# A change to a kernel

A Trainium2 kernel in raw Bass. Each change is traced through the code before it is run; then its result is given, and at the end why.

## The inputs

From the reference program:

~~~python
D_MODEL = 1024
BATCH = 1
SEQ = 128
DEPTH = 2
DEC_BATCH = 1
DEC_SEQ = 128
PAST_LEN = 128
GRID_W = 64
NORM_EPS = 1e-6
MLA_HEADS = 4
MLA_NOPE = 128
MLA_ROPE = 64
MLA_V = 128
Q_LORA = 384
KV_LORA = 256
ROPE_BASE = 10000.0
MLA_SCALE = (MLA_NOPE + MLA_ROPE) ** -0.5
Q_BLOCK = 128
GDN_HEADS = 4
GDN_DK = 64
GDN_DV = 64
GDN_CONV = 3
GDN_CHUNK = 64
RWKV_HEADS = 4
RWKV_N = 64
RWKV_W_LORA = 64
RWKV_A_LORA = 64
RWKV_G_LORA = 128
RWKV_GN_EPS = 64e-5
N_EXPERTS = 64
TOP_K = 8
N_GROUPS = 8
TOPK_GROUPS = 4
D_EXPERT = 256
D_SHARED = 256
ROUTE_SCALE = 2.5
MOE_BLOCK = 128
MLA_W = MLA_HEADS * MLA_V
GDN_QK = GDN_HEADS * GDN_DK
GDN_W = GDN_HEADS * GDN_DV
RWKV_W = RWKV_HEADS * RWKV_N
MIX_W = MLA_W + GDN_W + RWKV_W
GDN_CONV_CH = 2 * GDN_QK + GDN_W
P_MLA = Q_LORA + KV_LORA + MLA_ROPE
P_GDN = GDN_CONV_CH + GDN_W + 4 * GDN_HEADS
P_RWKV = 3 * RWKV_W + 2 * RWKV_W_LORA + 2 * RWKV_A_LORA + RWKV_G_LORA
P_IN = P_MLA + P_GDN + P_RWKV
~~~

The reference program's inputs, by name, type and shape:

~~~text
x_prompt: float32 [1, 128, 1024]
x_sample: float32 [1, 128, 1024]
cache_mla_ckv: float32 [1, 2, 128, 256]
cache_mla_kpe: float32 [1, 2, 128, 64]
state_gdn: float32 [1, 2, 2, 4, 64, 64]
state_rwkv: float32 [1, 2, 2, 4, 64, 64]
c: float32 [1, 1024]
c_ctx: float32 [1024]
ada_w: float32 [2, 1024, 6144]
ada_b: float32 [2, 6144]
norm1: float32 [2, 1024]
w_in: float32 [2, 1024, 2896]
mla_q_norm: float32 [2, 384]
mla_w_uq: float32 [2, 384, 768]
mla_kv_norm: float32 [2, 256]
mla_w_ukv: float32 [2, 256, 1024]
gdn_conv: float32 [2, 3, 768]
gdn_a_log: float32 [2, 2, 4]
gdn_dt_bias: float32 [2, 2, 4]
gdn_norm: float32 [2, 64]
rwkv_mu_prev: float32 [2, 1152]
rwkv_mu_next: float32 [2, 1152]
rwkv_w0: float32 [2, 2, 256]
rwkv_w2: float32 [2, 2, 64, 256]
rwkv_a0: float32 [2, 2, 256]
rwkv_a2: float32 [2, 2, 64, 256]
rwkv_g2: float32 [2, 128, 256]
rwkv_k_k: float32 [2, 256]
rwkv_k_a: float32 [2, 256]
rwkv_r_k: float32 [2, 4, 64]
rwkv_gn_w: float32 [2, 256]
rwkv_gn_b: float32 [2, 256]
w_out: float32 [2, 1024, 1024]
norm2: float32 [2, 1024]
moe_router: float32 [2, 1024, 64]
moe_bias: float32 [2, 64]
moe_w_gu: float32 [2, 64, 1024, 512]
moe_w_down: float32 [2, 64, 256, 1024]
shared_w_gu: float32 [2, 1024, 512]
shared_w_down: float32 [2, 256, 1024]
norm_f: float32 [1024]
~~~

## The kernel

This version passes the check below. Parts that the changes do not touch are left out, as marked.

~~~python
from contextlib import ExitStack
import numpy as np
import concourse.bass as bass
from concourse import mybir
# ... lines 5 to 10 stand in the diff
AX = mybir.AxisListType.X
T = 128
D = 1024
KD = D // 128
# ... lines 15 to 41 left out
MORE = TOP_K * 2 * T // CAP
# ... lines 43 to 45 left out
NOWHERE = 2 * T
# ... lines 47 to 51 left out
for _n, _w in [("ident", 128), ("ones", 128), ("tri0", 128), ("tri1", 128), ("strict0", 128), ("strict1", 128),
               ("cen0", 128), ("cen1", 128), ("prev", 128), ("next", 128), ("half0", 1), ("half1", 1),
               ("cos", 64), ("sin", 64), ("before", 64), ("iota", 2 * T + CAP), ("index", 64)] + \
# ... lines 55 to 57 left out
def constants():
    p, f = np.arange(T)[:, None], np.arange(T)[None, :]
    c = {"ident": p == f, "ones": np.ones((T, T)), "tri0": p <= f, "tri1": p >= f, "strict0": p < f,
         "strict1": p > f, "cen0": (p <= f) * 1.0 - (p < T // 2), "cen1": (p >= f) * 1.0 - (p >= T // 2),
         "prev": p == f - 1, "next": p == f + 1, "half0": p < T // 2, "half1": p >= T // 2}
# ... lines 63 to 65 left out
    c["cos"] = np.stack([np.cos(ang)] * 2, 2).reshape(T, ROPE)
    c["sin"] = np.stack([-np.sin(ang), np.sin(ang)], 2).reshape(T, ROPE)
    i, j = np.arange(8)[:, None], np.arange(8)[None, :]
    c["iota"] = np.arange(2 * T + CAP)[None, :] + 0 * p
    c["index"] = 1 + np.arange(EXPERTS)[None, :] + 0 * p
    c["before"] = np.broadcast_to((j < i).reshape(1, 64), (T, 64))
    for k in range(LEVELS):
        L = 1 << k
        m = (p // (2 * L) == f // (2 * L)) & (p // L % 2 == 0) & (f // L % 2 == 1)
        for d, mask in enumerate((m, m.T)):
            c[f"level{k}_{d}"] = np.concatenate([mask[64 * b:64 * b + 64, 64 * b:64 * b + 64] for b in range(2)])
# ... lines 77 to 83 stand in the diff
def chunk_parts(l, c):
    return [(l, 1, q) for q in {1: [0], 2: [1], 3: [2, 3]}.get(c, [])]
# ... lines 86 to 93 left out
def solve_tiles(kind):
    both = [(g, b) for g in range(2) for b in range(2)]
    t = [(("T1", kind, g, b), "A") for g, b in both]
    for k in range(1, LEVELS):
        t += [(("X", kind, g, k, b), "V") for g, b in both]
# ... lines 99 to 102 left out
    t += [(("V", kind, g, b), "AV"[b]) for g, b in both]
    t += [(("W", kind, g, b), "V") for g, b in both]
    return t + [(("O", kind, 0), "V"), (("O", kind, 1), "V"), (("S", kind), "V")]
def plan(l):
    t = []
    t += [(("biasT",), "V"), (("ada", 0, 0), "A"), (("modT", 0, 0), "V")] * (l == 0)
    t += [(("h1", g, n), "VA"[g]) for g in range(2) for n in range(2)]
    turning = None
    for c in range(ZC):
        t += [(("z", c, g), "A") for g in range(2)]
        t += [(("modT",) + turning, "V")] if turning else []
# ... lines 114 to 122 left out
    t += [(("qT", k), "A") for k in range(2)] + [(("qpe", g), "V") for g in range(2)] + [(("half", l, 2, 0), "A")]
    t += [(("qpeT", g), "A") for g in range(2)]
    t += [(("kT", h), "A") for h in range(HEADS)] + [(("decay",), "V")]
    t += [(("v", b), "V") for b in range(3)] + [(("half", l, 2, 1), "V")]
# ... lines 127 to 133 stand in the diff
    t += [((s, g), "V") for g in range(2) for s in ("kk", "qk")] + [(("kS", 1), "V"), (("qS", 1), "V")]
    t += [(("half", l + 1, 0, 1), "V")] if ahead_parts(l) else []
    t += [((s, g), "A") for g in range(2) for s in ("wdT", "gdT")]
    t += [((s, g), "V") for g in range(2) for s in ("wpre", "apre")] + [(("rgate", g), "A") for g in range(2)]
    t += [(("modT", l + 1, 0), "V")] if ahead_parts(l) else []
# ... lines 139 to 141 left out
    for g in range(2):
        t += [(("cc", 1), "A"), (("S0T", 1), "V")] * g
        t += [((s, g, d, e), "V") for d in range(2) for s in ("PB", "PK") for e in range(2)]
    t += [(("RS", e), "A") for e in range(2)] + [(("R", 0), "A")] + [(("R", 1, e), "A") for e in range(2)]
    t += solve_tiles("rwkv")
    t += [(("mixT", g, n), "A") for g in range(2) for n in range(2)]
    t += [(("out", n, g), "V") for n in range(2) for g in range(2)]
# ... lines 149 to 154 stand in the diff
    def __init__(self):
        self.order, self.index, self.who, self.rank, self.start, self.used = [], [], [], [], [], []
        total, used = 0, {"V": 0, "A": 0}
# ... lines 158 to 175 left out
    def emptied(self, l, name):
        return self.rank[l][name]
def pieces(l):
    p = [("ada", 0, 0, q) for q in range(4)] * (l == 0)
    for c in range(ZC):
        p += [("w_in", c)] + [("ada",) + part for part in chunk_parts(l, c)]
    p += ["uq", "ukv"]
    spare = [("ada", l, 2, q) for q in range(4)] + [("ada",) + part for part in ahead_parts(l)]
# ... lines 184 to 196 left out
    before = [(a, b) for a in range(LAYERS) for b in range(3) if (a, b) < (la, j)]
# ... lines 198 to 201 left out
    earlier = [w for w, s in PIECES[l][:i] if s == PIECES[l][i][1]]
# ... lines 203 to 211 left out
def build(nc, a, consts, outs):
    tiles = Tiles()
    def shared_banks(l):
        early = [tiles.bank(l, ("route", g)) for g in range(2)]
        rest = [n for n in range(8) if n not in early + [tiles.bank(l, ("pos",))]]
        return rest[0:4] + early + rest[4:5]
    y_prompt, y_sample, new_ckv, new_kpe, new_gdn, new_rwkv = outs
    with ExitStack() as ctx:
        def sb(name, n, parts=128):
            return ctx.enter_context(nc.sbuf_tensor(name, [parts, n], F32))
        def sem(name):
            return ctx.enter_context(nc.semaphore(name))
        ring = [sb(f"ring{s}", 4096) for s in range(SLOTS)]
        W1 = sb("W1", 8192)
        PR = sb("PR", 7168)
        C = sb("consts", CW)
# ... lines 228 to 236 stand in the diff
            o, w = CONSTS[name]
# ... lines 238 to 244 left out
        def v3(ap, k):
            return ap.rearrange("p (k n) -> p k n", k=k)
        ident = cst("ident")
# ... lines 248 to 254 stand in the diff
                        ("k_a", 256), ("r_k", 256), ("gn_w", 256), ("gn_b", 256), ("bias", 64), ("a_log", 8),
# ... lines 256 to 286 left out
        mix3 = v3(PR[:, 0:5760], 3)
        conv_sq = [PR[:, 5760:6272], PR[:, 6272:6784]]
        conv_t = [[W1[:, o:o + CONV], W1[:, o + CONV:o + 2 * CONV]] for o in range(4160, 7232, 2 * CONV)]
        o = 0
        mla = {}
        for name, w in [("cqn", 768), ("ckvn", 768), ("kpe", 192), ("cqT", 768), ("ckvT", 768), ("kpeT", 384),
                        ("qpe", 512), ("kT", 1536), ("v", 1536)]:
            mla[name] = W1[:, o:o + w]
# ... lines 295 to 314 left out
        KRT = [work(g, 4096, 1024).rearrange("p (d q s t) -> p d q s t", d=2, q=2, s=2) for g in range(2)]
# ... lines 316 to 326 left out
        for g in range(2):
            o = 3584 * g
            nat.append({})
            for name, w in [("lw", 512), ("a", 512), ("kd", 512), ("Bf", 512), ("Kf", 512), ("gate", 256), ("kk", 256),
                            ("wdT", 512)]:
                nat[g][name] = PR[:, o:o + w]
# ... lines 333 to 344 left out
        R = {"gdn": gdn_R, "rwkv": rw_R}
# ... lines 346 to 353 stand in the diff
        rows_hi = v3(PR[:, 4096:5120].bitcast(BF16), 2)
        rows_mid = v3(PR[:, 5120:6144].bitcast(BF16), 2)
        rows_lo = v3(Z[:, 5120:6144].bitcast(BF16), 2)
# ... lines 357 to 363 stand in the diff
            o += w
        assert o <= 5120
        actT = [v3(moe[f"actT{i}"], 2) for i in range(2)]
# ... lines 367 to 376 stand in the diff
        xo = v3(PR[:, 4096:6144], 2)
        normf = HT[:, 0:D]
# ... lines 379 to 385 left out
        filled = sem("tile_filled")
        empty = {"V": sem("tile_emptied_v"), "A": sem("tile_emptied_a")}
# ... lines 388 to 397 left out
        mod_ready = sem("modulation_ready")
# ... lines 399 to 445 left out
        xT = {"A": sem("xT_ready_a"), "V": sem("xT_ready_v")}
# ... lines 447 to 449 left out
        t_full = sem("act_turned")
# ... lines 451 to 458 stand in the diff
        identb_ready = sem("identity_bf16_ready")
# ... lines 460 to 465 left out
        block = ctx.enter_context(nc.Block())
        @block.sync
        def _(sp):
# ... lines 469 to 479 left out
            for l in range(LAYERS):
                def piece(i, k, n, src):
# ... lines 482 to 485 left out
                    elif held:
                        sp.wait_ge(filled, tiles.filled(l, last_tile(held)))
                    dst = ring[slot][:, 0:k * n]
                    if len(src.shape) == 3:
                        sp.dma_start(v3(dst, k), src).then_inc(ring_in[slot], 16)
                    else:
                        dst = dst.rearrange("p (h k n) -> p h k n", h=2, k=k // 2)
                        for h in range(2):
                            sp.dma_start(dst[:, h, :, :], src[:, h, :, :]).then_inc(ring_in[slot], 16)
# ... lines 495 to 524 left out
                def main_pair(p, u, first):
                    for i in range(2):
                        s = 2 * u + i
                        if first:
                            if s < 3:
                                sp.wait_ge(filled, tiles.filled(l, last_tile([w for w, t in PIECES[l] if t == s][-1])))
# ... lines 531 to 588 left out
            for g, dst in enumerate((y_prompt, y_sample)):
                sp.wait_ge(y_ready, g + 1)
                sp.dma_start(dst[0], xo[:, g, :]).then_inc(y_out, 16)
# ... lines 592 to 595 left out
        def _(pe):
# ... lines 597 to 604 left out
            def need(l, name):
                pe.wait_ge(empty[tiles.who[l][name]], tiles.emptied(l, name))
# ... lines 607 to 615 left out
            for l in range(LAYERS):
# ... lines 617 to 656 left out
                def gate(w, q, h):
                    b = tile(l, ("gate", w, q, h))
                    for k in range(4):
                        last = mm(b[:, 128 * k:128 * k + 128],
                                  modT[:, l, 2 + 3 * w, 4 * h + k, q:q + 1].to_broadcast([128, T]), ident, True, True)
                    last.then_inc(filled, 1)
# ... lines 663 to 753 left out
                need(l, ("ckvT", 2))
# ... lines 755 to 773 left out
                need(l, ("qpeT", 1))
                need(l, ("v", 2))
                need(l, ("kT", 3))
# ... lines 777 to 784 left out
                for n, (g, h) in enumerate(ATTEND):
# ... lines 786 to 789 left out
                        last = pe.transpose(b[:, 128 * q:128 * q + 128], prob[h % 2][:, 128 * q:128 * q + 128], ident)
# ... lines 791 to 799 stand in the diff
                        last = mm(b[:, 0:128], pT[h % 2][:, q, :], vv[:, g + q, 128 * h:128 * h + 128],
# ... lines 801 to 804 left out
                def solve(ki):
# ... lines 806 to 821 left out
                    for k in range(1, LEVELS):
                        for g in range(2):
                            out = [tile(l, ("X", kind, g, k, b)) for b in range(2)]
                            pe.wait_ge(lm_ready, 2 * LEVELS * (2 * l + ki) + (2 * k + g + 1))
                            need(l, ("T1", kind, g, 1) if k == 1 else ("Y", kind, g, k - 1, 1))
                            blocks(out, Lm[k % 2][g], Tm[g])
                        for g in range(2):
                            if k < LEVELS - 1:
                                out = [tile(l, ("Y", kind, g, k, b)) for b in range(2)]
                                need(l, ("X", kind, g, k, 1))
                                if k > 1:
                                    need(l, ("YT", kind, g, k - 1, 0))
                                    need(l, ("YT", kind, g, k - 1, 1))
                                blocks(out, TT[g], XX[g])
                            out = [tile(l, ("YT", kind, g, k, b)) for b in range(2)]
                            if k == LEVELS - 1:
                                need(l, ("X", kind, g, k, 1))
# ... lines 839 to 853 left out
                        out = [tile(l, ("V", kind, g, d)) for d in range(2)]
# ... lines 855 to 938 left out
                b = tile(l, ("S", "gdn"))
# ... lines 940 to 965 left out
                for g in range(2):
# ... lines 967 to 981 left out
                    for d in range(2):
                        for name, src in (("PB", BT), ("PK", KTh)):
                            out = [tile(l, (name, g, d, e)) for e in range(2)]
                            for q in range(2):
                                for e in range(2):
                                    part = slice(64 * e, 64 * e + 64)
# ... lines 988 to 994 left out
                for q in range(2):
                    for d in range(2):
                        for e in range(2):
                            part = slice(64 * e, 64 * e + 64)
# ... lines 999 to 1011 left out
                for d in range(2):
                    for q in range(2):
                        for e in range(2):
                            part = slice(64 * e, 64 * e + 64)
# ... lines 1016 to 1025 left out
                for g in range(2):
                    b = tile(l, ("O", "rwkv", g))
                    need(l, ("W", "rwkv", g, 1))
# ... lines 1029 to 1035 left out
                b = tile(l, ("S", "rwkv"))
# ... lines 1037 to 1051 left out
                need(l, ("mixT", 1, 1))
                for n in range(2):
                    w = v3(piece(("w_out", n))[:, :], KD)
                    for g in range(2):
                        b = tile(l, ("out", n, g))
                        for k in range(KD):
                            last = mm(b, hT[:, k, 128 * g:128 * g + 128], w[:, k, :], k == 0, k == KD - 1)
                        last.then_inc(filled, 1)
                to_columns("h2", 3)
                need(l, ("h2", 0, 1))
                need(l, ("h2", 1, 1))
                w = v3(piece("router")[:, 0:KD * EXPERTS], KD)
                for g in range(2):
                    b = tile(l, ("route", g))
# ... lines 1066 to 1068 left out
                for g in range(2):
                    for n in range(2):
                        bk = tile(l, ("rows", g, n))
                        for k in range(4):
# ... lines 1073 to 1078 stand in the diff
                sh_banks = shared_banks(l)
                sums, xy, tb, gb = sh_banks[0:4], sh_banks[4:6], sh_banks[6], tiles.bank(l, ("pos",))
                gub = xy
                for g in range(2):
# ... lines 1083 to 1089 stand in the diff
                mm(bk[:, 64:128], cst("strict0"), chosen[:, 1, :], False, True)
                mm(bk[:, 128:192], cst("ones"), chosen[:, 0, :], True, False)
                mm(bk[:, 128:192], cst("ones"), chosen[:, 1, :], False, True).then_inc(filled, 1)
                assert order[0] == len(tiles.order[l])
                pe.wait_ge(down_in[3], l * DOWN_LAYER[3] + 16)
                for g in range(2):
# ... lines 1096 to 1098 left out
                    for f in range(2):
                        last = pe.transpose(P[:, tb, 128 * f:128 * f + 128], act_[g][:, 128 * f:128 * f + 128], ident)
                    last.then_inc(sh_turn, 1)
                    pe.wait_ge(sh_ready, l * 2 + (g + 1))
                    for n in range(2):
                        for f in range(2):
                            last = pe.matmul(P[:, sums[2 * g + n], :], actT[g][:, f, :],
# ... lines 1106 to 1108 left out
                need(l, ("pos",))
                base = l * PAIRS_LAYER
# ... lines 1111 to 1117 stand in the diff
                            for g in range(2):
                                last = pe.matmul(P[:, xy[k // 4], 128 * (k % 4):128 * (k % 4) + 128],
                                                 part[:, g, 128 * k:128 * k + 128], oh[i][:, g, :],
# ... lines 1121 to 1123 left out
                def gate_up(i, n, s0, loaded, free=None):
# ... lines 1125 to 1128 left out
                    if free is not None:
                        pe.wait_ge(act_done, free)
                    pe.wait_ge(w_ready, n + 1)
                    pe.nop().then_inc(narrow_turns, 1)
                    for k in range(KD):
                        for s in range(2):
                            last = pe.matmul(P[64 * s:64 * s + 64, gb, :], xe[i][:, k, 64 * s:64 * s + 64],
# ... lines 1136 to 1138 left out
                def turn(i, n, free=None):
                    pe.wait_ge(act_done, n + 1)
                    if free is not None:
                        pe.wait_ge(t_ready, free)
                    pe.nop().then_inc(narrow_turns, 1)
                    for f in range(2):
                        pe.transpose(P[:, tb, 128 * f:128 * f + 128], act_[i][:, 128 * f:128 * f + 128], ident)
                    for g in range(2):
                        last = mm(P[:, tb, 256 + 128 * g:384 + 128 * g], oh[i][:, g, :], identb, True, True)
                    last.then_inc(t_full, 1)
                def weigh(i, n):
                    for g in range(2):
                        last = pe.matmul(P[:, gb, 0:1], ow[i][:, g, :], cst("ones")[:, 0:1], start=g == 0, stop=g == 1,
                                         skip_group_check=True)
                    last.then_inc(w_full, 1)
                def down_proj(i, n, s0, loaded, free=None):
# ... lines 1155 to 1157 left out
                    if free is not None:
                        for eng in "AV":
                            pe.wait_ge(xT[eng], free)
                    pe.nop().then_inc(narrow_turns, 1)
                    for h in range(2):
                        for f in range(2):
                            for s in range(2):
                                last = pe.matmul(P[64 * s:64 * s + 64, xy[h], :], aeT[i][:, f, 64 * s:64 * s + 64],
# ... lines 1166 to 1168 left out
                def combine(i, n):
                    pe.wait_ge(lo_ready, 2 * n + 2)
# ... lines 1171 to 1177 stand in the diff
                def main_pair(p, u, it, first=False, final=False):
# ... lines 1179 to 1217 left out
                def no_more(n):
                    for sm_ in (xT_full, w_full, g_full, t_full, y_full, summed):
                        pe.nop().then_inc(sm_, n)
# ... lines 1221 to 1233 left out
        def _(act):
            def row(ap, l):
                return ap[l:l + 1, :].partition_broadcast(128)
            def f(l, name):
                act.wait_ge(filled, tiles.filled(l, name))
                return P[:, tiles.bank(l, name), :]
            def done(ins, name):
                assert tiles.rank[now[0]][name] == cnt[0] + 1 and tiles.who[now[0]][name] == "A", name
                cnt[0] += 1
                ins.then_inc(empty["A"], 1)
# ... lines 1244 to 1259 left out
            for l in range(LAYERS):
# ... lines 1261 to 1266 left out
                def norm(which, n):
                    for g in range(2):
                        if which:
                            act.wait_ge(empty["V"], tiles.emptied(l, ("out", 1, g)))
# ... lines 1271 to 1359 left out
                for blk in range(3):
                    name = ("ckvT", blk)
                    b = f(l, name)
                    act.activation(ckvT[:, :, 128 * blk:128 * blk + 128], v3(b[:, 0:256], 2), ACT.Copy)
                    done(act.activation(kpeT[:, 128 * blk:128 * blk + 128], b[0:64, 256:384], ACT.Copy), name)
                for q in CONVS[8:10]:
                    convolved(*q)
                for hp in range(2):
                    name = ("qT", hp)
                    done(act.activation(qT[:, 2 * hp:2 * hp + 2, :, :].rearrange("p h g t -> p (h g t)"), f(l, name),
                                        ACT.Copy), name)
# ... lines 1371 to 1378 left out
                for g in range(2):
                    name = ("qpeT", g)
                    done(act.activation(qpeT[:, g, :, :].rearrange("p h t -> p (h t)"), f(l, name)[0:64, :],
                                        ACT.Copy), name)
                for h in range(HEADS):
                    name = ("kT", h)
                    done(act.activation(kT[:, h, :], f(l, name)[:, 0:384], ACT.Copy), name)
                act.wait_ge(filled, tiles.filled(l, ("v", 2)))
# ... lines 1387 to 1393 left out
                def attend(n):
# ... lines 1395 to 1399 left out
                                         bias=sm["mx"][:, h:h + 1], scale=MLA_SCALE, accum_out=sm["sum"][:, h:h + 1])
# ... lines 1401 to 1415 stand in the diff
                    kind = KINDS[ki]
                    def take(dst, name):
                        done(act.activation(dst.rearrange("p d h n -> p (d h n)"), f(l, name)[dst_rows(name), :], ACT.Copy),
# ... lines 1419 to 1432 left out
                    for g in range(2):
                        name = ("V", kind, g, 0)
                        done(act.activation(VV[g][64:128, :, :], v3(f(l, name)[64:128, 0:256], HEADS), ACT.Copy), name)
                act.wait_ge(filled, tiles.filled(l, ("mla", 1, 3)))
# ... lines 1437 to 1442 left out
                for g in range(2):
                    for s in range(2):
                        name = ("qkT", g, s)
                        done(act.activation(qkT[g][:, s, :, :].rearrange("p h t -> p (h t)"), f(l, name)[0:64, :],
                                            ACT.Copy), name)
                act.wait_ge(gates_v, l * 4 + 4)
                act.wait_ge(empty["V"], tiles.emptied(l, ("decay",)))
# ... lines 1450 to 1503 left out
                for g in range(2):
                    for s in ("KTt", "RT", "BT", "KhT"):
                        name = (s, g)
                        b = f(l, name).rearrange("p (d q t) -> p d q t", d=2, q=2)
                        dst = {"KTt": KRT[g][:, :, :, 0, :], "RT": KRT[g][:, :, :, 1, :], "BT": BT[g], "KhT": KTh[g]}[s]
                        done(act.activation(dst, b, ACT.Copy), name)
                name = ("cc", 1)
                done(act.activation(sm["ecc"][:, 0:4], f(l, name)[:, 0:4], ACT.Exp), name)
                for e in range(2):
                    name = ("RS", e)
                    done(act.activation(rw_o[1].rearrange("p (q e n) -> p q e n", q=2, e=2)[:, :, e, :],
                                        v3(f(l, name)[:, 0:128], 2), ACT.Copy), name)
                name = ("R", 0)
                done(act.activation(nat[0]["lw"], f(l, name), ACT.Copy, scale=-1.0), name)
                for e in range(2):
                    name = ("R", 1, e)
                    done(act.activation(nat[1]["lw"].rearrange("p (r e n) -> p r e n", r=4, e=2)[:, :, e, :],
                                        v3(f(l, name)[:, 0:256], 4), ACT.Copy, scale=-1.0), name)
# ... lines 1522 to 1527 left out
                for g in range(2):
                    for n in range(2):
                        name = ("mixT", g, n)
                        done(act.activation(hT[:, 4 * n:4 * n + 4, 128 * g:128 * g + 128], v3(f(l, name), 4), ACT.Copy),
                             name)
                root_table()
                norm(1, l * 2 + 2)
                act.wait_ge(mod_ready, 2 * l + 2)
                columns(1)
                for g in range(2):
                    name = ("route", g)
                    done(act.activation(sm["scores"][:, 64 * g:64 * g + 64], f(l, name)[:, 0:EXPERTS], ACT.Sigmoid), name)
                for g in range(2):
                    for n in range(2):
                        name = ("rows", g, n)
# ... lines 1543 to 1548 stand in the diff
                for g in range(2):
                    act.wait_ge(sh_full, l * 2 + (g + 1))
                    act.activation(sg[g], P[:, gub[g], 0:FF], ACT.Silu).then_inc(sh_silu, 1)
                for g in range(2):
                    act.wait_ge(sh_turn, l * 2 + (g + 1))
                    act.activation(actT[g][:, :, :].rearrange("p f t -> p (f t)"), P[:, tb, 0:256], ACT.Copy
                                   ).then_inc(sh_ready, 1)
                base = l * PAIRS_LAYER
                xy, gb = sh_banks[4:6], tiles.bank(l, ("pos",))
                def x_half(i, n):
                    act.wait_ge(xT_full, n + 1)
                    act.activation(xe[i][:, 0:4, :], v3(P[:, xy[0], :], 4), ACT.Copy).then_inc(xT["A"], 1)
                def silu(i, n):
                    act.wait_ge(g_full, n + 1)
                    act.activation(sg[i], P[:, gb, 0:FF], ACT.Silu).then_inc(silu_e, 1)
                def turned(i, n):
                    act.wait_ge(t_full, n + 1)
                    act.activation(ohT[i], v3(P[:, tb, 256:512], 2), ACT.Copy)
                    act.activation(aeT[i], v3(P[:, tb, 0:256], 2), ACT.Copy).then_inc(t_ready, 1)
                def weights(i, n):
                    act.wait_ge(w_full, n + 1)
                    act.activation(slot_w[:, i:i + 1], P[:, gb, 0:1], ACT.Copy).then_inc(w_ready, 1)
                def y_parts(n):
# ... lines 1572 to 1580 stand in the diff
                    if not (final and u == 1):
                        x_half(1 - u, n + 1)
# ... lines 1583 to 1585 left out
                    y_parts(n)
# ... lines 1587 to 1596 left out
                def more_pair(j):
# ... lines 1598 to 1602 left out
                    y_parts(n)
                def no_more(n):
# ... lines 1605 to 1612 stand in the diff
                            more_pair(j0)
                        else:
# ... lines 1615 to 1623 left out
            for g in range(2):
                act.activation(PR[:, 0:D], x[:, g, :], ACT.Square, accum_out=sm["ss"][:, g:g + 1])
                act.drain()
            act.activation(sm["rs"][:, 0:2], sm["ss"][:, 0:2], ACT.Sqrt, bias=sm["eps"], scale=1.0 / D
                           ).then_inc(rs_ready, 1)
        @block.vector
        def _(dve):
            def f(l, name):
                dve.wait_ge(filled, tiles.filled(l, name))
                return P[:, tiles.bank(l, name), :]
            def done(ins, name):
                assert tiles.rank[now[0]][name] == cnt[0] + 1 and tiles.who[now[0]][name] == "V", name
                cnt[0] += 1
                ins.then_inc(empty["V"], 1)
            def tt(out, p, q, op):
                return dve.tensor_tensor(out, p, q, op)
# ... lines 1640 to 1650 left out
            for l in range(LAYERS):
# ... lines 1652 to 1668 left out
                def second_half(la, j):
                    name = ("half", la, j, 1)
                    dve.wait_ge(empty["A"], tiles.emptied(l, ("half", la, j, 0)))
                    done(tt(stage, stage, f(l, name), ALU.add), name)
                def take_ada(la, j):
# ... lines 1674 to 1688 left out
                    dve.nop().then_inc(mod_col if j == 0 else mod_ready, 1)
# ... lines 1690 to 1704 left out
                def neighbours(n):
                    g, c = CONVS[n]
                    zc = z[:, g, SHIFTED[c]:SHIFTED[c] + CONV]
                    if n >= 4:
                        dve.wait_ge(filled, tiles.filled(l, ("conv",) + CONVS[n - 4]))
# ... lines 1710 to 1718 left out
                dve.wait_ge(empty["A"], tiles.emptied(l, ("z", 2, 1)))
# ... lines 1720 to 1746 left out
                dve.wait_ge(empty["A"], tiles.emptied(l, ("z", 3, 1)))
# ... lines 1748 to 1778 left out
                dve.wait_ge(empty["A"], tiles.emptied(l, ("z", 4, 1)))
                for n in range(4, 8):
                    neighbours(n)
                dve.wait_ge(empty["A"], tiles.emptied(l, ("z", 5, 1)))
                for n in range(8, 10):
                    neighbours(n)
                for g in range(2):
# ... lines 1786 to 1792 left out
                    else:
# ... lines 1794 to 1796 left out
                        dst = rt[:, 0, 0:256].rearrange("p (h a s n) -> p (h a) s n", h=4, a=2, s=2)
# ... lines 1798 to 1836 left out
                def solve(ki):
# ... lines 1838 to 1840 left out
                    for g in range(2):
                        dve.wait_ge(lm_ready, 2 * LEVELS * (2 * l + ki) + (g + 1))
                        tt(v3(TT[g].rearrange("p d h n -> p (d h n)"), 8), many(eye, 8),
                           v3(Lm[0][g].rearrange("p d h n -> p (d h n)"), 8), ALU.subtract).then_inc(tt_ready, 1)
# ... lines 1845 to 1874 left out
                dve.wait_ge(filled, tiles.filled(l, ("mla", 1, 3)))
                for g in range(2):
                    dve.wait_ge(empty["A"], tiles.emptied(l, ("row", g, 1)))
# ... lines 1878 to 1996 left out
                for g in range(2):
                    if g:
                        name = ("S0T", g)
                        b = f(l, name)
                        dve.wait_ge(empty["A"], tiles.emptied(l, ("cc", g)))
# ... lines 2002 to 2014 left out
                for g in range(2):
# ... lines 2016 to 2029 left out
                    tt(o4, o4, wide(st8[g][:, 0:4], 64), ALU.subtract)
# ... lines 2031 to 2036 left out
                for g in range(2):
# ... lines 2038 to 2048 left out
                    tt(r[g], oacc, nat[g]["gate"], ALU.mult)
# ... lines 2050 to 2054 left out
                dve.nop().then_inc(state_ready, 1)
                for n in range(2):
# ... lines 2057 to 2063 stand in the diff
                normalise(l * 2 + 1, 1)
                for g in range(2):
                    scores = sm["scores"][:, 64 * g:64 * g + 64]
                    dve.wait_ge(empty["A"], tiles.emptied(l, ("route", g)))
# ... lines 2068 to 2078 left out
                    tt(v3(PR[:, 0:64], 8), many(grp, 8), wide(grp, 8), ALU.is_gt)
# ... lines 2080 to 2082 left out
                    tt(w64, w64, PR[:, 0:64], ALU.add)
# ... lines 2084 to 2106 left out
                for g in range(2):
                    dve.wait_ge(sh_silu, l * 2 + (g + 1))
                    tt(by_chunk(act_[g]), by_chunk_in(P[:, sh_banks[4 + g], FF:2 * FF]), by_chunk_in(sg[g]), ALU.mult
# ... lines 2110 to 2112 left out
                dve.scalar_tensor_tensor(out=moe["pos"], in0=bk[:, 0:128], scalar=1.0, in1=moe["chosen"], op0=ALU.add,
                                         op1=ALU.mult)
                done(dve.tensor_copy(moe["cnt"], bk[:, 128:192]), name)
                assert cnt[0] == max(r for n, r in tiles.rank[l].items() if tiles.who[l][n] == "V")
                dve.drain()
                dve.nop().then_inc(cnt_ready, 1)
                dve.tensor_scalar(moe["pos"], moe["pos"], -1.0, None, ALU.add)
                dve.drain()
                base = l * PAIRS_LAYER
                sums, xy, gb = sh_banks[0:4], sh_banks[4:6], tiles.bank(l, ("pos",))
# ... lines 2123 to 2131 left out
                def x_half(i, n):
                    dve.wait_ge(xT_full, n + 1)
                    dve.tensor_copy(xe[i][:, 4:8, :], v3(P[:, xy[1], :], 4)).then_inc(xT["V"], 1)
                def gated(i, n):
                    dve.wait_ge(silu_e, n + 1)
                    dve.scalar_tensor_tensor(out=by_chunk(act_[i]), in0=by_chunk_in(P[:, gb, FF:2 * FF]),
                                             scalar=slot_w[:, i:i + 1], in1=by_chunk_in(sg[i]), op0=ALU.mult,
                                             op1=ALU.mult).then_inc(act_done, 1)
# ... lines 2140 to 2149 stand in the diff
                    if not (final and u == 1):
                        x_half(1 - u, n + 1)
# ... lines 2152 to 2155 left out
                    y_parts(n)
# ... lines 2157 to 2167 left out
                def more_pair(j):
# ... lines 2169 to 2184 left out
                    y_parts(n)
                def no_more(n):
# ... lines 2187 to 2194 stand in the diff
                            more_pair(j0)
                        else:
# ... lines 2197 to 2204 left out
                dve.nop().then_inc(own_step, 1)
# ... lines 2206 to 2212 stand in the diff
                dve.nop().then_inc(x_done, 1)
# ... lines 2214 to 2219 left out
        def _(pool):
# ... lines 2221 to 2225 left out
            for l in range(LAYERS):
# ... lines 2227 to 2231 left out
                for ki, kind in enumerate(KINDS):
                    for k in range(LEVELS):
                        for g in range(2):
# ... lines 2235 to 2238 left out
                            elif k > 2:
                                pool.wait_ge(filled, tiles.filled(l, ("X", kind, g, k - 2, 1)))
# ... lines 2241 to 2247 left out
                for g in range(2):
                    pool.wait_ge(empty["A"], tiles.emptied(l, ("rows", g, 1)))
                    pool.tensor_tensor(rows[:, g, :], rows[:, g, :], rows_hi[:, g, :], ALU.subtract)
# ... lines 2251 to 2268 left out
                src, dst = row["first"], row["scan"]
                for k in range(6):
# ... lines 2271 to 2274 left out
                    src, dst = dst, src
# ... lines 2276 to 2343 left out
~~~

## The check

Each version is built for the chip and then run in the instruction-level simulator with its race detector on. The run must end, and the outputs must be finite and agree with the reference within bounds. A version can fail by a data race, a semaphore race, a deadlock, NaN or inf, wrong values, a read of memory that it has not written, or a refusal by the build. The simulator fills memory that was never written with NaN and refuses most reads of bytes that still belong to an earlier tile.

## Change 1, to the kernel above

~~~diff
--- before.py
+++ after.py
@@ -5,6 +5,7 @@
 F32 = mybir.dt.float32
 I32 = mybir.dt.int32
 BF16 = mybir.dt.bfloat16
+F32R = mybir.dt.float32r
 U32 = mybir.dt.uint32
 ALU = mybir.AluOpType
 ACT = mybir.ActivationFunctionType
@@ -77,7 +78,7 @@
     c["far"] = -BIG * (p == f)
     c["eye"] = p % 64 == np.arange(64)[None, :]
     return np.concatenate([np.asarray(c[n], np.float32).reshape(T, -1) for n in CONSTS], 1)
-GATES = [(w, q, n) for w in range(2) for q in range(2) for n in range(2)]
+GATES = [[(w, q, n) for q in range(2) for n in range(2)] for w in range(2)]
 ATTEND = [(g, h) for g in range(2) for h in range(HEADS)]
 KINDS = ["gdn", "rwkv"]
 CONVS = [(g, c) for c in range(5) for g in range(2)]
@@ -127,7 +128,7 @@
     t += [(("score", g, h), "A") for g, h in ATTEND[0:2]] + [(("modT", l, 2), "V")]
     for i, (g, h) in enumerate(ATTEND):
         t += [(("pT", g, h), "V")] + [(("score",) + q, "A") for q in ATTEND[i + 2:i + 3]]
-        t += [(("gate",) + GATES[i], "A"), (("mla", g, h), "V")]
+        t += [(("gate",) + q, "A") for q in GATES[0][i:i + 1]] + [(("mla", g, h), "V")]
         t += [(("half", l + 1, 0, 0), "A")] if i == 3 and ahead_parts(l) else []
     t += [(("qkT", g, s), "A") for g in range(2) for s in range(2)]
     t += [(("row", g, d), "A") for g in range(2) for d in range(2)]
@@ -149,6 +150,7 @@
     t += [(("h2", g, n), "VA"[g]) for g in range(2) for n in range(2)]
     t += [(("route", g), "A") for g in range(2)]
     t += [(("rows", g, n), "A") for g in range(2) for n in range(2)]
+    t += [(("gate",) + q, "A") for q in GATES[1]]
     t += [(("pos",), "V")]
     return t
 class Tiles:
@@ -228,9 +230,11 @@
         X = sb("x", 2 * D)
         HT = sb("hT", KD * 2 * T)
         Z = sb("z", 6144)
-        GB = sb("gateB", 4096)
+        GB = sb("gateB", 2048)
         SP = sb("small_params", 3088)
         SM = sb("small", 1796)
+        YR = ctx.enter_context(nc.sbuf_tensor("y_parts", [128, 2 * D], F32R))
+        OHT = ctx.enter_context(nc.sbuf_tensor("onehot_turned", [128, 4 * T], F32R))
         most = ctx.enter_context(nc.sbuf_tensor("more_blocks", [128, 1 + 2 * MORE], I32))
         P = ctx.enter_context(nc.psum_tensor("P", [128, 8, 512], F32))
         def cst(name, parts=128):
@@ -248,7 +252,7 @@
         x = v3(X[:, :], 2)
         hT = v3(HT[:, :], KD)
         z = v3(Z[:, 0:2 * P_IN], 2)
-        gateB = GB[:, :].rearrange("p (w g n) -> p w g n", w=2, g=2)
+        gateB = GB[:, :].rearrange("p (g n) -> p g n", g=2)
         o = 0
         small = {}
         for name, w in [("q_norm", QL), ("kv_norm", KVL), ("gdn_norm", N), ("w0", 512), ("a0", 512), ("k_k", 256),
@@ -346,8 +350,7 @@
         eye = cst("eye")
         down = [v3(W1[:, 2048 * s:2048 * s + 2048], 2) for s in range(SLOTS)]
         xe = [v3(PR[:, 1024 * i:1024 * i + 1024], KD) for i in range(2)]
-        y_rest = v3(PR[:, 2048:3072], 2)
-        y_hi, y_mid = (v3(PR[:, o:o + 512].bitcast(BF16), 2) for o in (3072, 3584))
+        y_hi, y_lo = v3(YR[:, 0:D], 2), v3(YR[:, D:2 * D], 2)
         sg = [PR[:, 6144 + 256 * i:6400 + 256 * i] for i in range(2)]
         act_ = [PR[:, 6656 + 256 * i:6912 + 256 * i] for i in range(2)]
         rows = v3(PR[:, 2048:4096], 2)
@@ -357,7 +360,7 @@
         o = 0
         moe = {}
         for name, w in [("chosen", 128), ("pos", 128), ("cnt", 64), ("actT0", 256), ("actT1", 256),
-                        ("oh0", 128), ("oh1", 128), ("ow0", 256), ("ow1", 256), ("tT0", 384), ("tT1", 384), ("y_lo", 512),
+                        ("oh0", 128), ("oh1", 128), ("ow0", 256), ("ow1", 256), ("actT_0", 256), ("actT_1", 256),
                         ("first", 64), ("over", 64), ("scan", 64), ("slot", 64), ("hold", 64),
                         ("hit", 64 * MORE // 2), ("eid", MORE), ("off", MORE), ("sum", MORE)]:
             moe[name] = Z[:, o:o + w]
@@ -367,10 +370,8 @@
         chosen, pos = v3(moe["chosen"], 2), v3(moe["pos"], 2)
         oh = [v3(moe[f"oh{i}"].bitcast(BF16), 2) for i in range(2)]
         ow = [v3(moe[f"ow{i}"], 2) for i in range(2)]
-        tT = [moe[f"tT{i}"] for i in range(2)]
-        aeT = [v3(t[:, 0:256], 2) for t in tT]
-        ohT = [v3(t[:, 256:384].bitcast(BF16), 2) for t in tT]
-        y_lo = v3(moe["y_lo"].bitcast(BF16), 2)
+        aeT = [v3(moe[f"actT_{i}"], 2) for i in range(2)]
+        ohT = [v3(OHT[:, 2 * T * i:2 * T * i + 2 * T], 2) for i in range(2)]
         slot_w = sm["slot_w"]
         xs = v3(PR[:, 2048:4096], 2)
         xs1 = v3(W1[:, 0:2048], 2)
@@ -451,8 +452,6 @@
         t_ready = sem("turned_ready")
         y_full = sem("y_full")
         hi_ready = sem("y_hi_ready")
-        rest_ready = sem("y_rest_ready")
-        mid_ready = sem("y_mid_ready")
         lo_ready = sem("y_lo_ready")
         w_full = sem("slot_weights_full")
         w_ready = sem("slot_weights_ready")
@@ -791,9 +790,10 @@
                     last.then_inc(filled, 1)
                     for q in ATTEND[n + 2:n + 3]:
                         score(*q)
-                    if n % 4 == 0:
-                        pe.wait_ge(mod_ready, 2 * l + 1 + n // 4)
-                    gate(*GATES[n])
+                    if n == 0:
+                        pe.wait_ge(mod_ready, 2 * l + 1)
+                    for q in GATES[0][n:n + 1]:
+                        gate(*q)
                     b = tile(l, ("mla", g, h))
                     need(l, ("pT", g, h))
                     for q in range(nk):
@@ -1073,6 +1073,9 @@
                             last = pe.transpose(bk[:, 128 * k:128 * k + 128],
                                                 hT[:, 4 * n + k, 128 * g:128 * g + 128], ident)
                         last.then_inc(filled, 1)
+                pe.wait_ge(mod_ready, 2 * l + 2)
+                for q in GATES[1]:
+                    gate(*q)
                 bk = tile(l, ("pos",))
                 need(l, ("route", 1))
                 w = v3(piece("shared")[:, :], KD)
@@ -1083,7 +1086,7 @@
                     for k in range(KD):
                         last = mm(P[:, gub[g], :], hT[:, k, 128 * g:128 * g + 128], w[:, k, :], k == 0, k == KD - 1)
                     last.then_inc(sh_full, 1)
-                need(l, ("rows", 1, 1))
+                need(l, ("gate",) + GATES[1][-1])
                 pe.wait_ge(chosen_ready, l + 1)
                 mm(bk[:, 0:64], cst("strict0"), chosen[:, 0, :], True, True)
                 mm(bk[:, 64:128], cst("ones"), chosen[:, 0, :], True, False)
@@ -1111,7 +1114,7 @@
                 def gather(i, n, free=None):
                     pe.wait_ge(oh_ready, n + 1)
                     if free is not None:
-                        pe.wait_ge(rest_ready, 2 * free)
+                        pe.wait_ge(lo_ready, 2 * free)
                     pe.nop().then_inc(narrow_turns, 1)
                     for k in range(KD):
                         for q, part in enumerate((rows_hi, rows_mid, rows_lo)):
@@ -1171,7 +1174,7 @@
                     pe.nop().then_inc(narrow_turns, 1)
                     for g in range(2):
                         for h in range(2):
-                            for part in (y_hi, y_mid, y_lo):
+                            for part in (y_hi, y_lo):
                                 last = pe.matmul(P[:, sums[2 * g + h], :], ohT[i][:, g, :], part[:, h, :], start=False,
                                                  stop=True, skip_group_check=True)
                     return last
@@ -1401,15 +1404,17 @@
                     done(ins, name)
                     act.drain()
                     act.nop().then_inc(prob_ready, 1)
+                def spread_gate(w, q, h):
+                    name = ("gate", w, q, h)
+                    dst = gateB[:, q, 512 * h:512 * h + 512].rearrange("p (q k) -> p k q", k=4)
+                    done(act.activation(dst, v3(f(l, name), 4), ACT.Copy), name)
                 attend(0)
                 attend(1)
                 for n in range(8):
                     if n + 2 < 8:
                         attend(n + 2)
-                    w, q, h = GATES[n]
-                    name = ("gate", w, q, h)
-                    dst = gateB[:, w, q, 512 * h:512 * h + 512].rearrange("p (q k) -> p k q", k=4)
-                    done(act.activation(dst, v3(f(l, name), 4), ACT.Copy), name)
+                    for q in GATES[0][n:n + 1]:
+                        spread_gate(*q)
                     if n == 3 and ahead_parts(l):
                         stage_ada(l + 1, 0)
                 def ainv(ki):
@@ -1543,6 +1548,9 @@
                         cols = slice(512 * n, 512 * n + 512)
                         act.activation(rows[:, g, cols], f(l, name), ACT.Copy)
                         done(act.activation(rows_hi[:, g, cols], f(l, name), ACT.Copy), name)
+                act.wait_ge(empty["V"], tiles.emptied(l, ("out", 1, 1)))
+                for q in GATES[1]:
+                    spread_gate(*q)
                 assert cnt[0] == max(r for n, r in tiles.rank[l].items() if tiles.who[l][n] == "A")
                 sh_banks = shared_banks(l)
                 gub, tb = sh_banks[4:6], sh_banks[6]
@@ -1572,9 +1580,6 @@
                     act.wait_ge(y_full, n + 1)
                     for h in range(2):
                         act.activation(y_hi[:, h, :], P[:, xy[h], :], ACT.Copy).then_inc(hi_ready, 1)
-                    for h in range(2):
-                        act.wait_ge(rest_ready, 2 * n + (h + 1))
-                        act.activation(y_mid[:, h, :], y_rest[:, h, :], ACT.Copy).then_inc(mid_ready, 1)
                 def main_pair(p, u, final=False):
                     n = base + p
                     silu(u, n)
@@ -1605,8 +1610,7 @@
                     act.drain()
                     for sm_ in (xT["A"], w_ready, silu_e, t_ready):
                         act.nop().then_inc(sm_, n)
-                    for sm_ in (hi_ready, mid_ready):
-                        act.nop().then_inc(sm_, 2 * n)
+                    act.nop().then_inc(hi_ready, 2 * n)
                 for j0, j1 in MORE_STEPS:
                     with act.If(2 * j0 < more_here):
                         if j1 == j0 + 1:
@@ -2057,7 +2061,7 @@
                     for g in range(2):
                         name = ("out", n, g)
                         cols = slice(512 * n, 512 * n + 512)
-                        tt(xs[:, g, cols], f(l, name), gateB[:, 0, g, cols], ALU.mult)
+                        tt(xs[:, g, cols], f(l, name), gateB[:, g, cols], ALU.mult)
                         dve.drain()
                         done(tt(x[:, g, cols], x[:, g, cols], xs[:, g, cols], ALU.add), name)
                         dve.drain()
@@ -2140,10 +2144,7 @@
                 def y_parts(n):
                     for h in range(2):
                         dve.wait_ge(hi_ready, 2 * n + (h + 1))
-                        tt(y_rest[:, h, :], P[:, xy[h], :], y_hi[:, h, :], ALU.subtract).then_inc(rest_ready, 1)
-                    for h in range(2):
-                        dve.wait_ge(mid_ready, 2 * n + (h + 1))
-                        tt(y_lo[:, h, :], y_rest[:, h, :], y_mid[:, h, :], ALU.subtract).then_inc(lo_ready, 1)
+                        tt(y_lo[:, h, :], P[:, xy[h], :], y_hi[:, h, :], ALU.subtract).then_inc(lo_ready, 1)
                 def main_pair(p, u, final=False):
                     n = base + p
                     gated(u, n)
@@ -2187,8 +2188,7 @@
                     dve.drain()
                     for sm_ in (oh_ready, xT["V"], act_done):
                         dve.nop().then_inc(sm_, n)
-                    for sm_ in (rest_ready, lo_ready):
-                        dve.nop().then_inc(sm_, 2 * n)
+                    dve.nop().then_inc(lo_ready, 2 * n)
                 for j0, j1 in MORE_STEPS:
                     with dve.If(2 * j0 < more_here):
                         if j1 == j0 + 1:
@@ -2206,7 +2206,7 @@
                 for g in range(2):
                     for h in range(2):
                         cols = slice(512 * h, 512 * h + 512)
-                        tt(xs[:, g, cols], P[:, sums[2 * g + h], :], gateB[:, 1, g, cols], ALU.mult)
+                        tt(xs[:, g, cols], P[:, sums[2 * g + h], :], gateB[:, g, cols], ALU.mult)
                 dve.drain()
                 tt(x[:, :, :], x[:, :, :], xs, ALU.add)
                 dve.drain()
~~~

### Trace

1. Hunks in order.
- `F32R` dtype name is added.
- `GATES` becomes two lists of four, one for each `w`.
- `plan`: four gate tiles stay in attention; four are added after `rows` and before `pos`.
- `GB` goes from 4096 to 2048 columns. `YR` [128, 2048] and `OHT` [128, 512], both F32R, are added. `gateB` loses its `w` index.
- `y_rest` and `y_mid` go. `y_hi` and `y_lo` move to `YR`, `ohT` to `OHT`, and `aeT` to 256-column areas in `Z`.
- Semaphores `rest_ready` and `mid_ready` go.
- PE: attention gates are limited to w=0; w=1 gates follow `rows`. The `need` on `rows` becomes one on the last gate; `gather` waits on `lo_ready`; `combine` uses two parts.
- ACT: `spread_gate` is added, with w=1 gates after `rows`; the mid copies go, as do their increments in `no_more`.
- DVE: `y_parts` is one subtract per half; the two `gateB` reads lose an index; the `no_more` increments are trimmed.

2. Space. `GB` frees 2048*4 = 8192 bytes. `YR` takes 8192 and `OHT` 2048. Net growth is 2048 bytes per partition. `CW` and `SLOTS` stand in left-out lines, so the total cannot be formed. The growth is small. In `Z` the list becomes 384+128 = 512 columns shorter for `tT0`, `tT1` → `actT_*` (768 to 512) and `y_lo` (512 gone), so 768 fewer in all (correcting the 512). The assert `o <= 5120` still holds.

3. Operands. Does `combine` mix dtypes? `ohT[i][:, g, :]` is F32R [128,128] and `part[:, h, :]` is F32R [128,512]: both sides match, and the output is one 512-column fp32 bank. `y_hi` is written by `act.activation(y_hi[:, h, :], P[:, xy[h], :], ACT.Copy)`, and `y_lo` by a DVE subtract with one PSUM input and one SBUF input, which meets the limit of one PSUM tensor input. `turned` writes `ohT` before its `t_ready` increment. `aeT` stays fp32. No illegal operand appears.

4. Semaphores of the y path. Per n, `hi_ready` rises by 2 and DVE waits for 2n+1, then 2n+2. `lo_ready` rises by 2 and `combine` waits for 2n+2. `gather` must not overwrite `xy` before both readers are done: `pe.wait_ge(lo_ready, 2 * free)` covers DVE's subtract from `P[:, xy[h], :]`, and that subtract waited for the matching ACT copy through `hi_ready`. Both readers are covered. `no_more` adds 2n to each remaining semaphore, matching two increments per pair. Closed.

5. `gateB` with one plane. Can ACT write w=1 values while DVE still reads w=0? ACT runs `act.wait_ge(empty["V"], tiles.emptied(l, ("out", 1, 1)))`. The DVE read `tt(xs..., gateB[:, g, cols], ALU.mult)` is followed by `dve.drain()` before that tile's `done`. Ordered. For the final DVE read: PE's `need(l, ("gate",) + GATES[1][-1])` precedes the `pos` matmuls, and DVE reads `pos` before the expert sums. Ordered. The attention gates of the next layer need the `x` that DVE produces after reading `gateB`, since its norm and projections come first.

6. Tile order and ranks. PE: `route` 0,1; four `rows`; `gate(*q)` for four; `tile(l, ("pos",))`. `plan` lists the same. ACT: route, rows, then `spread_gate`, matching the ranks that `done` asserts. Does `pe.wait_ge(mod_ready, 2 * l + 2)` deadlock? ACT waits on the same value before `columns(1)`, whose output feeds the route matmuls, so it has already been reached. No cycle.

7. PSUM banks in the tail. `Tiles` holds a `start` for each layer and an `index` for each tile; the lines that form the bank are left out. The printed facts are eight banks, tiles taken in issue order, and `rest = [n for n in range(8) if n not in early + [...]]`. Eleven tiles now run from `route` 0 to `pos`, so at least three banks are used twice. Taking the rotation that `start` plus `index` suggests, with route 0 in bank r:
- route: r, r+1
- rows: r+2, r+3, r+4, r+5
- gates: r+6, r+7, r+8 = r, r+9 = r+1
- pos: r+10 = r+2
Before the change `pos` took r+6, and no tile after `route` used r or r+1.

8. Who else writes r and r+1? `shared_banks` returns `early` at positions 4 and 5, so `xy` = [r, r+1], and PE sets `gub = xy`. The shared projection is `mm(P[:, gub[g], :], hT[...], w[:, k, :], k == 0, ...)`. For g=0, k=0 it overwrites bank r, where `("gate",1,1,0)` stands; for g=1 it overwrites bank r+1, holding `("gate",1,1,1)`.

9. Does a wait separate them? PE order after the fourth gate is:
- `bk = tile(l, ("pos",))`: whatever occupancy wait it carries concerns bank r+2, whose earlier tile is `rows` (0,0).
- `need(l, ("route", 1))`: an ACT count reached before the rows tiles.
- `piece("shared")`: the weights' arrival.
- the `gub` matmuls, with `sh_full`.
- only then `need(l, ("gate",) + GATES[1][-1])`.
No printed wait before the matmuls covers ACT's read of gate tiles 3 and 4.

10. ACT's side. It reads them in `spread_gate`: `done(act.activation(dst, v3(f(l, name), 4), ACT.Copy), name)`, where `f` waits on `filled` only. ACT reaches `sh_full` later, so that cannot hold PE back. At l=0, PE can start g=0, k=0 on bank r right after the fourth gate is issued, while ACT still has gates to copy. The same bank and quadrants then have a PE write and an ACT read with no order between them. The Trainium skill's PSUM page says such pairs are not arbitrated: they raise `PSUM_COLLISION` and can return wrong data.

11. Could the old wait have covered this? `need(l, ("rows", 1, 1))` stood in the same place, after the shared matmuls, and was enough because `route` was the last user of those two banks. The new need protects `sums` and `tb`, but comes too late for `gub`.

12. Weighing. Semaphore counts, the single `gateB` and operand legality close. The fault met first is in layer 0's tail: PE's shared gate/up matmuls overwrite the banks of the last two new gate tiles with no wait for ACT's copies. It rests on the eight-bank rotation, whose line is left out but which the printed bookkeeping fits. The forecast is a data race on PSUM; overwritten gate values would be its consequence.

Verdict before the run: it fails with a data race (chance of passing: 12 in 100).

### Result

The version failed with a data race.

~~~text
PsumBankConflict: PSUM bank conflict (core 0): Activation READ(P) and the earlier PE WRITE(P) both use PSUM bank 0, partitions 0-31, and nothing orders them: the earlier instruction is PE instruction #1893 and engine Activation is only synchronized with PE instructions through #1883.
Prior Instruction I-3323 :  PE Matmult out=[dt.float32@P_set:[[4096, 128], [1, 512]]] in=[dt.float32@ring3_set+2560:[[4096, 128], [1, 512]], dt.float32@hT_set+1280:[[2048, 128], [1, 128]]] start_tensor_calc=False stop_tensor_calc=False tile_size=(128, 128) tile_position=(0, 0) 
Current Instruction I-8528 : ACT Activation wait:S[tile_filled]>=313 out=[dt.float32@gateB_set+1024:[[2048, 128], [1, 4], [4, 128]]] in=[dt.float32@P_set:[[4096, 128], [1, 512]], 0, 1, 0] func=ActivationFunctionType.Copy  update:S[tile_emptied_a]++1
~~~

## Trying a fix

Steps 8 to 10 found it: PE #1893, the shared projection with `hT_set+1280` (g=0, k=5), writes bank 0. ACT's `spread_gate` at `gateB_set+1024`, tile `("gate", 1, 1, 0)`, still reads it. The last-gate `need` belongs before both projections.

~~~diff
--- before.py
+++ after.py
@@ -1078,5 +1078,5 @@
                     gate(*q)
                 bk = tile(l, ("pos",))
-                need(l, ("route", 1))
+                need(l, ("gate",) + GATES[1][-1])
                 w = v3(piece("shared")[:, :], KD)
                 sh_banks = shared_banks(l)
@@ -1087,5 +1087,4 @@
                         last = mm(P[:, gub[g], :], hT[:, k, 128 * g:128 * g + 128], w[:, k, :], k == 0, k == KD - 1)
                     last.then_inc(sh_full, 1)
-                need(l, ("gate",) + GATES[1][-1])
                 pe.wait_ge(chosen_ready, l + 1)
                 mm(bk[:, 0:64], cst("strict0"), chosen[:, 0, :], True, True)
~~~

ACT's count for the last gate includes the routes, the rows and all four gate copies, so both shared banks are free before PE writes, and the later `pos`, `sums` and `tb` writes stay covered. ACT needs only the filled gates and DVE's `out` tiles there, so no cycle appears. No count or space changes. The remaining risk is a fault in the expert loop, the F32R operands or their precision, which the first stop could have hidden. Chance of passing: 77 in 100.

The patched version passed the check.

The pass confirms that ACT's copies of the gates were what the early wait had to cover, and that the moved wait brings no deadlock and no second fault that the check sees; the patched version was not run on a chip. It cures the fault. The g=0 projection now also waits for the fourth gate, though the third frees its bank, and the overlap with ACT's rows and gate copies is given up. A separate wait before each g would keep a little of it.

## Why change 1 failed

The rule is that PE may write the same bank and quadrants again only where that write is ordered after the last read of the tile in them. Here the order must come from a wait written by hand, because the matmuls enter the hand-chosen `gub` banks without a call of `tile`. Before the change `route` was the last tile in them, so `need(l, ("route", 1))` protected the same lines. A chip could lose gate data where the two accesses meet, since the skill's PSUM page says that the hardware does not arbitrate between them.

The trace in hindsight. Steps 7 to 10 decided it and hold: two of the new gates take the `gub` banks, and no wait for their copies precedes the shared matmuls. Step 2's first figure is false: `tT0` and `tT1` together become 256 columns shorter, not 384+128 = 512, but the same step corrects its total to 768. Recounted: 2+4+4+1 = 11 tiles; net SBUF growth 2048 bytes. Step 7 rested on left-out lines for the bank rule; bank 0 in the message fits it with r = 0. Step 2 could not form the space total. The patched version keeps the buffers, the F32R operands and the y-path semaphores as change 1 left them, so its pass settles the doubts of steps 2 to 4 for the check, not for a chip.

To carry over. When tiles are added to a rotating PSUM order whose later code reuses banks by another tile's name, recompute which tile last held each bank, and check that the wait before the first reuse covers that tile's reader.
